# A change to a kernel

A Trainium2 kernel in raw Bass. Each change is traced through the code before it is run; then its result is given, and at the end why.

## The inputs

From the reference program:

~~~python
D_MODEL = 1024
BATCH = 1
SEQ = 1024
DEPTH = 2
GRID_W = 64
CTX_LEN = 256
MIX_WIDTH = 2 * D_MODEL
S5_WIDTH = MIX_WIDTH // 2
RG_WIDTH = MIX_WIDTH - S5_WIDTH
IN_WIDTH_EVEN = 2 * S5_WIDTH + 2 * RG_WIDTH
S5_GROUP = 16
S5_GROUPS = S5_WIDTH // S5_GROUP
S5_STATE = 64
S5_CHUNK = 128
RG_HEADS = 4
RG_HEAD_DIM = RG_WIDTH // RG_HEADS
RG_C = 8.0
CONV_W = 4
ML_WIDTH = MIX_WIDTH
IN_WIDTH_ODD = 2 * ML_WIDTH
ML_HEADS = 4
ML_HEAD_DIM = ML_WIDTH // ML_HEADS
ML_QKV_BLOCK = 4
ML_CHUNK = 64
EPS = 1e-6
kernel_name = 'hybrid_s5_rglru_mlstm_prefix_dit'
~~~

The reference program's inputs, by name, type and shape:

~~~text
x: float32 [1, 1024, 1024]
c: float32 [1, 1024]
ctx: float32 [1, 256, 1024]
c_ctx: float32 [1024]
norm_g: float32 [2, 1024]
mod_w: float32 [2, 1024, 3072]
mod_b: float32 [2, 3072]
final_g: float32 [1024]
e_w_in: float32 [1, 1024, 4096]
e_w_out: float32 [1, 2048, 1024]
s5_a_re: float32 [1, 2, 64, 64]
s5_a_im: float32 [1, 2, 64, 64]
s5_log_dt: float32 [1, 2, 64]
s5_b_re: float32 [1, 2, 64, 64, 16]
s5_b_im: float32 [1, 2, 64, 64, 16]
s5_c_re: float32 [1, 2, 64, 16, 64]
s5_c_im: float32 [1, 2, 64, 16, 64]
s5_d: float32 [1, 1024]
s5_glu_w: float32 [1, 1024, 1024]
s5_glu_b: float32 [1, 1024]
rg_conv_w: float32 [1, 4, 1024]
rg_conv_b: float32 [1, 1024]
rg_wa: float32 [1, 2, 4, 256, 256]
rg_ba: float32 [1, 2, 1024]
rg_wx: float32 [1, 2, 4, 256, 256]
rg_bx: float32 [1, 2, 1024]
rg_lam: float32 [1, 2, 1024]
o_w_in: float32 [1, 1024, 4096]
o_w_out: float32 [1, 2048, 1024]
ml_conv_w: float32 [1, 4, 2048]
ml_conv_b: float32 [1, 2048]
ml_wq: float32 [1, 512, 4, 4]
ml_wk: float32 [1, 512, 4, 4]
ml_wv: float32 [1, 512, 4, 4]
ml_w_if: float32 [1, 2, 3, 2048, 8]
ml_b_if: float32 [1, 2, 8]
ml_norm_g: float32 [1, 2048]
ml_skip: float32 [1, 2048]
~~~

## The kernel

This version passes the check below. Parts that the changes do not touch are left out, as marked.

~~~python
import math
from contextlib import ExitStack
import concourse.bass as bass
import concourse.mybir as mybir
F32 = mybir.dt.float32
F32R = mybir.dt.float32r
ALU = mybir.AluOpType
ACT = mybir.ActivationFunctionType
AX = mybir.AxisListType
P = 128
BANK = 512
D = 1024
DT = D // P
CTX, LAT = 256, 1024
TOK = CTX + LAT
# ... lines 16 to 19 left out
G, ST, HC = 64, 64, 16
# ... lines 21 to 27 left out
PARTS = [(0, 0), (0, 1), (1, 0)]
# ... lines 29 to 31 left out
MH, MD = 4, 512
HT_ = MD // P
NBLK = TOK // P
CBLK = CTX // P
LBLK = LAT // P
# ... lines 37 to 70 left out
def build(nc, A, out):
    with ExitStack() as ctx:
# ... lines 73 to 80 left out
        def sem(name):
            name = lineage(name)[0]
            if name not in sems:
                sems[name] = ctx.enter_context(nc.semaphore(name))
            return sems[name]
        def past(name, n):
            return sem(name), n + lineage(name)[1]
# ... lines 88 to 91 left out
        def mm(o, lhsT, rhs, k, n):
            return nc.tensor.matmul(o, lhsT, rhs, start=(k == 0), stop=(k == n - 1))
        AR0 = -(-nc.sbuf_base // 32) * 32
        AR = sb("arena", 47520)
        ps = ctx.enter_context(nc.psum_tensor("ps", [P, 8, BANK], F32))
# ... lines 97 to 101 left out
        HT = at(HTo, DT * TOK).rearrange("p (k t) -> p k t", k=DT)
# ... lines 103 to 105 left out
        PV = sb("param_cols", 384)
# ... lines 107 to 113 left out
        ident = sb("ident", 128)
        ones = sb("ones", 128)
        cols = sb("const_cols", 4)
        lamc = sb("rg_decay", 32)
        W0 = -(-nc.sbuf_base // 32) * 32
        W = sb("weights", 2048)
        Wv = W[:, :].rearrange("p (s k n) -> p s k n", s=2, k=DT)
        GW0 = -(-nc.sbuf_base // 32) * 32
        GW = sb("weights2", 2048)
# ... lines 123 to 175 left out
        bn = rb(0, 2048).rearrange("p (r q h) -> p r q h", r=2, h=HC)
# ... lines 177 to 192 left out
        scanP = sb("s5_scan_tmp", 256)
# ... lines 194 to 242 left out
        W4 = scanP[:, 0:192].rearrange("p (m t o) -> p m t o", m=3, o=4)
# ... lines 244 to 259 left out
        HL = over("h_full", DT * TOK, AR0 + 4 * XTo, F32)[:, :].rearrange("p (k t) -> p k t", k=DT)
# ... lines 261 to 263 left out
        ow_out = A["o_w_out"][0].rearrange("(h k p) (m n) -> h m p k n", p=P, n=P, h=MH)
        row = [at(1280 * n, TOK)[0:64] for n in range(8)]
        rLI, rLF, rA, rB, rC, rM, rRes, rO = row
        gs1 = MODv[:, 1, 16:24]
# ... lines 268 to 277 stand in the diff
        YB = SM[:, 0:400].rearrange("p (d j i h) -> p d j i h", d=2, j=QB, i=NBLK)
        TB = SM[:, 400:440].rearrange("p (d h j) -> p d h j", d=2, h=MH)
        TR = SM[0:64, 440:480].rearrange("p (d h j) -> p d h j", d=2, h=MH)
        cmask = SM[:, 480:992].rearrange("p (d c) -> p d c", d=2)
        YBh = SM[:, 992:1072].rearrange("p (d q i) -> p d q i", d=2, q=NQ)
        cE = SM[:, 1072:1152].rearrange("p (d q i) -> p d q i", d=2, q=NQ)
        nX = SM[:, 1152:1160].rearrange("p (d q) -> p d q", d=2)
        bst = SM[:, 1160:1172].rearrange("p (j n) -> p j n", j=2)
        bmask2 = SM[:, 1208:1336].rearrange("p (b o) -> p b o", o=4)
        EMT = PV[:, 320:384].rearrange("p (j d h) -> p j d h", j=LBLK, d=2)
        EMh = scanP[:, 192:208].rearrange("p (j d) -> p j d", d=2)
        rden = scanP[:, 208:212].rearrange("p (j d) -> p j d", d=2)
        mv = scanP[:, 212:216].rearrange("p (j n) -> p j n", n=2)
        PH = alias("p_part0", 2 * NPC, 0, F32R).rearrange("p (z c) -> p z c", z=2)
        DC = alias("decays", 3584, 6656)
        XD = DC[:, 0:1536].rearrange("p (z c) -> p z c", z=2)
        F1 = DC[:, 1536:2560].rearrange("p (z d t) -> p z d t", z=2, d=2)
        Sp = DC[:, 2560:3584].rearrange("p (z c) -> p z c", z=2)
        XcR, XcH, XcL = [alias(n, 4 * TOK, o, t).rearrange("p (k t) -> p k t", k=4)
                         for n, o, t in (("xc_full", 15360, F32), ("xc_part0", 10240, F32R), ("xc_part1", 15360, F32R))]
        Vs_ = [alias(f"v_part{q}", 4 * TOK, 20480 + 5120 * q, F32R).rearrange("p (b e) -> p b e", b=NBLK) for q in range(2)]
        PR, PL = [alias(n, 2 * NPC, 30720, t).rearrange("p (z c) -> p z c", z=2) for n, t in (("p_full", F32), ("p_part1", F32R))]
        Ps = (PH, PL)
        Qs = [alias(f"q_part{q}", 2048, 37376 + 2048 * q, F32R).rearrange("p (z k t) -> p z k t", z=2, k=4) for q in range(2)]
        Xb = alias("xb_rows", 2 * LAT, 41472).rearrange("p (d t) -> p d t", d=2)
        Xm = alias("xm_tiles", 2 * TOK, 43520).rearrange("p (s t) -> p s t", s=2)
        Zt, Bt = [W[:, 1024 * q:1024 * q + 1024].rearrange("p (k t) -> p k t", k=4) for q in range(2)]
        Hb = GW[:, 0:1024].rearrange("p (j e) -> p j e", j=2)
        CR, CH, CL = [over(n, 512, GW0 + 4 * o, t)[:, :].rearrange("p (k c) -> p k c", k=4)
                      for n, o, t in (("qk_map_full", 1536, F32), ("qk_map_part0", 1024, F32R), ("qk_map_part1", 1536, F32R))]
        Cs, Xs = (CH, CL), (XcH, XcL)
        BDv = [A12[:, P * q:P * q + P] for q in range(2)]
        def pair_pieces(q, p):
            J0 = CBLK + 2 * q
            if p == 0:
                return [(I, d, 0, QW) for I in range(2) for d in range(2)]
            if 2 * p == J0:
                return [(J0, 0, 0, QW), (J0 + 1, 1, 0, QW), (J0 + 1, 0, P, P), (J0, 1, 0, P)]
            return [(I, int(I > J0), 0, QW) for I in (2 * p, 2 * p + 1)]
        PAIR_AT, PIECE_AT = [], []
# ... lines 318 to 375 left out
        def _(sp):
# ... lines 377 to 498 left out
            def decay_rows(i):
                for d in range(2):
                    sp.dma_start(Xb[:, d], bcast_row(i + MH * d)).then_inc(sem("xb_in"), 16)
            def mixing_rows(i, q):
                for o, src in ((Zt, z_d), (Bt, b_d)):
                    sp.dma_start(o, src[bass.ds(4 * i, 4), :, QW * q:QW * q + QW].rearrange("k p t -> p k t")).then_inc(sem("zt_in"), 16)
            def store_mixed(i, q):
                sp.wait_ge(*past("mix", 4 * i + (q + 1)))
                sp.dma_start(mx_d[bass.ds(4 * i, 4), :, QW * q:QW * q + QW].rearrange("k p t -> p k t"), Zt).then_inc(sem("mx_stored"), 16)
            def after_mixed(i, q):
                store_mixed(i, q)
                sp.wait_ge(*past("mx_stored", 64 * i + (16 * q + 16)))
# ... lines 511 to 525 stand in the diff
                if not last:
                    column_rows(i + 1)
                    sp.wait_ge(*past("p_ready", 20 * i + 20))
                    decay_rows(i + 1)
                    after_mixed(i, 1)
                    after_mixed(i, 2)
# ... lines 532 to 580 left out
        def _(pe):
# ... lines 582 to 746 left out
            def mix(h, i, s):
                xs, low = ((AOs, "ao_low"), (BOs, "bo_low"))[h]
# ... lines 749 to 814 left out
                odd_inputs(i + 1, 0)
                gate_sums(i, 1)
# ... lines 817 to 864 stand in the diff
                    for d in range(2):
                        Is = sources(q, j, d)
                        for n, I in enumerate(Is):
# ... lines 868 to 903 stand in the diff
            pe.wait_ge(*past("xm_ev", MT))
            pe.wait_ge(*past("em_ready", 1))
            for j in range(LBLK):
                nc.tensor.transpose(ps[:, 5, 64 * j:64 * j + 64], rA[0:64, P * j:P * j + P], ident[0:64, 0:64])
            pe.wait_ge(*past("yr_ready", 1))
            for b in range(NBLK):
# ... lines 910 to 918 stand in the diff
                    for h in range(2):
                        nc.tensor.matmul(ps[:, 2 * (b % 4) + h], Mbs[x][b % 2][:, k], Wos[w][k][:, BANK * h:BANK * h + BANK], start=(k == 0 and n == 0), stop=False, skip_group_check=True)
            def block_residual(b):
                pe.wait_ge(*past(f"xb2_in{b % 2}", 16 * (b // 2) + 16))
                for k in range(DT):
                    last = nc.tensor.matmul(ps[:, 2 * (b % 4) + k // 4, P * (k % 4):P * (k % 4) + P], Xt2[b % 2][:, k], ident[:, :], start=False, stop=(k % 4 == 3), skip_group_check=True)
                last.then_inc(sem("fin_mm"), 1)
            pe.wait_ge(*past("p_ready", 20 * MH))
            pe.wait_ge(*past("h_ev", 8 * MH - 1))
            for k in range(MT):
# ... lines 929 to 936 stand in the diff
                if b == 2:
                    pe.wait_ge(*past("h_ev", 8 * MH))
                if b == 3:
                    pe.wait_ge(*past("mx_ev", 8 * MH))
# ... lines 941 to 946 left out
        def _(act):
# ... lines 948 to 953 left out
            def norm(l):
# ... lines 955 to 957 left out
                for k in range(DT):
                    for w, (t0, n) in ((1, (0, CTX)), (0, (CTX, LAT))):
                        act.wait_ge(*past(f"nt_ready{l}", 2 * k + 2 - w))
                        o, i_ = (HT, HL)[l][:, k, t0:t0 + n], ntmp[l][k % 2][:, t0:t0 + n]
# ... lines 962 to 983 left out
            nc.scalar.activation(nat[:, 2, 1:2], nat[:, 2, 0:1], ACT.Exp).then_inc(sem("s5_dt"), 1)
# ... lines 985 to 1076 left out
            def high(o, x, name):
                nc.scalar.activation(o, x, ACT.Copy).then_inc(sem(name), 1)
# ... lines 1079 to 1113 left out
            def transposed(u):
                act.wait_ge(*past("bd_t", u + 1))
                nc.scalar.activation(BDT.rearrange("p m c -> p (m c)"), ps[:, 6, 0:3 * P], ACT.Copy).then_inc(sem("bdt_ready"), 1)
# ... lines 1117 to 1181 left out
            nc.scalar.activation(rA, rA, ACT.Exp, scale=-1.0).then_inc(sem("lf_exp"), 1)
            def high(o, x, name, scale=1.0):
                nc.scalar.activation(o, x, ACT.Copy, scale=scale).then_inc(sem(name), 1)
# ... lines 1185 to 1193 left out
            nc.scalar.activation(rA[0:32, 0:LAT], rM[0:32, CTX:TOK], ACT.Exp, scale=-1.0)
            nc.scalar.activation(rA[32:64, 0:LAT][:, ::-1], rM[32:64, CTX:TOK], ACT.Exp, scale=-1.0).then_inc(sem("em_ready"), 1)
            act.wait_ge(*past("xr_ready", 1))
# ... lines 1197 to 1213 stand in the diff
                act.wait_ge(*past("xd_ready", 4 * i + (q + 1)))
                if not (isinstance(i, int) and i == 0 and q < 2):
                    act.wait_ge(*past("p_ready", 20 * i + (5 * q - 5)))
                for d in range(2):
                    nc.scalar.activation(F1[:, z, d], Xb[:, d, QW * q:QW * q + QW], ACT.Exp, bias=nX[:, d, q:q + 1])
                o = 0
                for I, d, c0, w in pair_pieces(q, J0 // 2):
# ... lines 1221 to 1241 stand in the diff
            def block_high(b):
# ... lines 1243 to 1266 stand in the diff
                    for k in range(5):
# ... lines 1268 to 1274 stand in the diff
            head(MH - 1, True)
            for k in range(5, MT):
                out_weights_high(k)
            act.wait_ge(*past("mx_stored", 64 * MH))
            for b in range(LBLK):
# ... lines 1280 to 1284 left out
                nc.scalar.activation(fss[:, b % 4:b % 4 + 1], fss[:, b % 4:b % 4 + 1], ACT.Sqrt, bias=cols[:, 0:1], scale=1.0 / D).then_inc(sem("fin_rms"), 1)
# ... lines 1286 to 1288 left out
        def _(dve):
            V = nc.vector
            link_n = [0]
# ... lines 1292 to 1419 left out
            n0 = link_n[0]
# ... lines 1421 to 1475 left out
                def ilink(ins):
                    k[0] += 1
                    ins.then_inc(sem("dve_chain"), 1)
                    dve.wait_ge(*past("dve_chain", per * i + (n0 + k[0])))
# ... lines 1480 to 1545 left out
            def low(o, x, h, name):
                V.tensor_tensor(o, x, h.bitcast(F32), ALU.subtract).then_inc(sem(name), 1)
# ... lines 1548 to 1636 left out
            n0, per = link_n[0], 6
            with dve.Fori(0, MT // 2) as i:
                k = [0]
                def ilink(ins):
                    k[0] += 1
                    ins.then_inc(sem("dve_chain"), 1)
                    dve.wait_ge(*past("dve_chain", per * i + (n0 + k[0])))
# ... lines 1644 to 1700 left out
            for q in range(QB - 1):
                for d in range(2):
# ... lines 1703 to 1707 left out
                    for I in done:
                        if runs and runs[-1][-1] == I - 1:
                            runs[-1].append(I)
                        else:
                            runs.append([I])
                    for r in runs:
# ... lines 1714 to 1720 stand in the diff
                dve.wait_ge(*past("c_high", i + 1))
                low(CL, CR, CH, "c_low")
                for k in range(4):
                    dve.wait_ge(*past("xc_high", 4 * i + (k + 1)))
                    low(XcL[:, k], XcR[:, k], XcH[:, k], "xc_low")
# ... lines 1726 to 1731 left out
            def block_low(b):
                dve.wait_ge(*past("mb_high", b + 1))
                low(MbL[b % 2], MbR[b % 2], MbH[b % 2], "mb_low")
            def out_weights_split(k0, k1):
                out_weights_gated(k0)
                for k in range(k0, k1):
                    if k + 1 < k1:
# ... lines 1739 to 1744 stand in the diff
                def ilink(ins):
# ... lines 1746 to 1844 stand in the diff
                    dve.wait_ge(*past("grow_in", 32))
# ... lines 1846 to 1868 stand in the diff
                r = fss[:, b % 4:b % 4 + 1]
                link(V.reciprocal(r, r))
# ... lines 1871 to 1874 left out
        def _(pool):
            GP = nc.gpsimd
            GP.memset(ident[:, :], 0.0).then_inc(sem("consts"), 1)
            GP.memset(ones[:, :], 1.0).then_inc(sem("consts"), 1)
            GP.memset(cols[:, :], EPS).then_inc(sem("consts"), 1)
# ... lines 1880 to 1964 left out
            with pool.Fori(0, MT // 2) as i:
                for s in range(2):
                    for z, kind in enumerate(("xm", "z")):
# ... lines 1968 to 1973 left out
                        GP.tensor_tensor(WXs[z][:, 1], Wv[:, z], WXs[z][:, 0].bitcast(F32), ALU.subtract).then_inc(sem(f"{kind}_split"), 1)
# ... lines 1975 to 1982 left out
            GP.memset(cmask, 0.0).then_inc(sem("cm"), 1)
            GP.memset(bmask2, 1.0).then_inc(sem("bm2"), 1)
            pool.wait_ge(*past("cm", 1))
            GP.affine_select(out=cmask[:, 0, 0:P], in_=cmask[:, 0, 0:P], compare_op=ALU.is_ge, fill=-1e30, base=0, pattern=[[1, P]], channel_multiplier=-1).then_inc(sem("cm"), 1)
            GP.affine_select(out=cmask[:, 1, P:2 * P], in_=cmask[:, 1, P:2 * P], compare_op=ALU.is_ge, fill=-1e30, base=0, pattern=[[-1, P]], channel_multiplier=1).then_inc(sem("cm"), 1)
            pool.wait_ge(*past("bm2", 1))
# ... lines 1989 to 2000 stand in the diff
                pool.wait_ge(*past("xb_in", 32 * i + 32))
                if not (isinstance(i, int) and i == 0 and q < 2):
                    pool.wait_ge(*past("p_ready", 20 * i + (5 * q - 5)))
                o = 0
                for I, d, c0, w in pair_pieces(q, J0 // 2):
                    m0 = P if w == P and d == 1 else 0
                    last = GP.tensor_tensor(XD[:, q % 2, o:o + w], Xb[:, d, QW * q + c0:QW * q + c0 + w], cmask[:, d, m0:m0 + w], ALU.add)
                    o += w
                last.then_inc(sem("xd_ready"), 1)
            def sum_up(i, q):
                z = q % 2
                n = 9 * q
                for p in range(NPR):
                    a, b = PAIR_AT[q][p]
                    pool.wait_ge(*past("p_ready", 20 * i + (5 * q + p + 1)))
                    if p == 0:
                        if not (isinstance(i, int) and i == 0 and q < 2):
                            pool.wait_ge(*past("pv_mm", 8 * i + (2 * q - 2)))
                        GP.tensor_tensor(Sp[:, z], PR[:, z, a:a + 2 * QW], PR[:, z, a + 2 * QW:b], ALU.add).then_inc(sem("sums"), 1)
# ... lines 2020 to 2023 left out
                    else:
                        d = pair_pieces(q, p)[0][1]
                        adds = ((QW * d, QW * d + QW, a), (QW * d, QW * d + QW, a + QW))
                    for s0, s1, o in adds:
# ... lines 2028 to 2046 stand in the diff
    import concourse.bacc as bacc
    from concourse import mybir as _mybir
# ... lines 2049 to 2058 left out
~~~

## The check

Each version is built for the chip and then run in the instruction-level simulator with its race detector on. The run must end, and the outputs must be finite and agree with the reference within bounds. A version can fail by a data race, a semaphore race, a deadlock, NaN or inf, wrong values, a read of memory that it has not written, or a refusal by the build. The simulator fills memory that was never written with NaN and refuses most reads of bytes that still belong to an earlier tile.

## Change 1, to the kernel above

~~~diff
--- before.py
+++ after.py
@@ -268,10 +268,23 @@
         NQ, QW, QB = 4, 2 * P, 1 + LAT // (2 * P)
         NPC = 26 * P
         NPR = NBLK // 2
-        LO = 40
-        QS = (12, 14, 21, 28)
-        SS = (16, 23, 30, 35)
-        QV = (12, 14, 16, 18)
+        NLO = 3
+        SLOTS = [("q", q, h) for q in range(2) for h in range(2)] + [("v", 0)]
+        for p in range(NPR):
+            SLOTS += [("v", p + 1), ("s", 0, p)]
+        SLOTS += [("q", 2, 0), ("q", 2, 1)]
+        for p in range(NPR):
+            SLOTS += [("v", p + 6), ("s", 1, p)]
+        SLOTS += [("v", 11), ("q", 3, 0), ("q", 3, 1)] + [("s", q, p) for q in (2, 3) for p in range(NPR)]
+        LO = len(SLOTS)
+        SLOT_AT = {x: n for n, x in enumerate(SLOTS)}
+        EVICTED = {x: sum(y[0] != "s" for y in SLOTS[:n + 1]) for n, x in enumerate(SLOTS)}
+        LOB = (0, 1, 7)
+        assert LO == 40 and [x for x in SLOTS if x[0] == "s"] == [("s", q, p) for q in range(NQ) for p in range(NPR)]
+        def slot_bank(*x):
+            return ps[:, LOB[SLOT_AT[x] % NLO]]
+        def slot_done(i, *x):
+            return LO * i + (SLOT_AT[x] + 1)
         def alias(name, n, o, dtype=F32):
             return over(name, n, AR0 + 4 * o, dtype)[:, :]
         SM = alias("att_small", 1440, 46080)
@@ -511,15 +524,15 @@
                 mixing_rows(i, q + 1)
             def head(i, last):
                 for k in (2, 3):
-                    sp.wait_ge(*past("lo_mm", LO * i + 3 * (k - 1)))
+                    sp.wait_ge(*past("lo_mm", slot_done(i, "v", 3 * k - 4)))
                     value_rows(i, k)
                 if not (isinstance(i, int) and i == 0):
                     store_mixed(i - 1, 3)
                     sp.wait_ge(*past("mx_stored", 64 * i))
                     mixing_rows(i, 0)
                 if not last:
-                    sp.wait_ge(*past("lo_mm", LO * i + 12))
                     for k in range(2):
+                        sp.wait_ge(*past("lo_mm", slot_done(i, "v", 3 * k + 8)))
                         value_rows(i + 1, k)
                 after_mixed(i, 0)
                 sp.wait_ge(*past("lo_mm", LO * i + LO))
@@ -817,48 +830,49 @@
             odd_inputs(MT // 2 - 1, 1)
             gate_sums(MT // 2 - 1, 0)
             gate_sums(MT // 2 - 1, 1)
-            def slot(i, c):
-                n = c - 2
-                vq = [x for a, w in ((0, 12), (12, 2), (14, 2), (21, 2), (28, 2)) for x in range(a, a + w)]
-                if n < 0:
-                    if not (isinstance(i, int) and i == 0):
-                        pe.wait_ge(*past("p_ready", 20 * i + (n + 1)))
-                elif n in vq:
-                    pe.wait_ge(*past("vq_ev", 20 * i + (vq.index(n) + 1)))
-                else:
-                    pe.wait_ge(*past("p_ready", 20 * i + ([x for x in range(LO) if x not in vq].index(n) + 1)))
-                return ps[:, c % 2]
-            def values(i):
-                for k in range(4):
+            def slot(i, *x):
+                c = SLOT_AT[x]
+                n, i_ = (c - NLO, i) if c >= NLO else (max(m for m in range(LO) if m % NLO == c), i - 1)
+                if not (c < NLO and isinstance(i, int) and i == 0):
+                    y = SLOTS[n]
+                    if y[0] == "s":
+                        pe.wait_ge(*past("p_ready", 20 * i_ + (NPR * y[1] + y[2] + 1)))
+                    else:
+                        pe.wait_ge(*past("vq_ev", 20 * i_ + EVICTED[y]))
+                return slot_bank(*x)
+            def value(i, n):
+                k, c = n // 3, n % 3
+                if c == 0:
                     pe.wait_ge(*past("bdv_ready", 4 * i + (k + 1)))
                     pe.wait_ge(*past(f"xm_in{k % 2}", 32 * i + (16 * (k // 2) + 16)))
-                    for c in range(3):
-                        o = slot(i, 3 * k + c)
-                        for b in range(4 * c, min(4 * c + 4, NBLK)):
-                            last = mm(o[:, P * (b % 4):P * (b % 4) + P], Xm[:, k % 2, P * b:P * b + P], BDv[k % 2], 0, 1)
-                        last.then_inc(sem("lo_mm"), 1)
+                o = slot(i, "v", n)
+                for b in range(4 * c, min(4 * c + 4, NBLK)):
+                    last = mm(o[:, P * (b % 4):P * (b % 4) + P], Xm[:, k % 2, P * b:P * b + P], BDv[k % 2], 0, 1)
+                last.then_inc(sem("lo_mm"), 1)
             def queries(i, q):
                 pe.wait_ge(*past("c_low", i + 1))
                 for h in range(2):
-                    o = slot(i, QS[q] + h)
+                    o = slot(i, "q", q, h)
                     for k in (2 * h, 2 * h + 1):
                         pe.wait_ge(*past("xc_low", 4 * i + (k + 1)))
                         for n, (a, b) in enumerate(PARTS):
                             last = mm(o[:, QW * (k % 2):QW * (k % 2) + QW], Cs[a][:, k], Xs[b][:, k, CTX + QW * q:CTX + QW * q + QW], n, 3)
                     last.then_inc(sem("lo_mm"), 1)
-            def scores(i, q):
-                pe.wait_ge(*past("vq_ev", 20 * i + (QV[q] - 2 * (q > 1) + 2 + 2 * (q > 1))))
-                for p in range(NPR):
-                    o = slot(i, SS[q] + p)
-                    for j in range(2):
-                        I = 2 * p + j
-                        for k in range(4):
-                            for n, (a, b) in enumerate(PARTS):
-                                last = mm(o[:, QW * j:QW * j + QW], Xs[a][:, k, P * I:P * I + P], Qs[b][:, q % 2, k], 3 * k + n, 12)
-                    last.then_inc(sem("lo_mm"), 1)
+            def score(i, q, p):
+                if p == 0:
+                    pe.wait_ge(*past("vq_ev", 20 * i + EVICTED["q", q, 1]))
+                o = slot(i, "s", q, p)
+                for j in range(2):
+                    I = 2 * p + j
+                    for k in range(4):
+                        for n, (a, b) in enumerate(PARTS):
+                            last = mm(o[:, QW * j:QW * j + QW], Xs[a][:, k, P * I:P * I + P], Qs[b][:, q % 2, k], 3 * k + n, 12)
+                last.then_inc(sem("lo_mm"), 1)
             def weighted(i, q):
                 u0 = isinstance(i, int) and i == 0 and q == 0
                 pe.wait_ge(*past("pl_ready", 20 * i + (5 * q + 5)))
+                if q == 0:
+                    pe.wait_ge(*past("vq_ev", 20 * i + EVICTED["v", 11]))
                 for j in range(2):
                     if not u0:
                         pe.wait_ge(*past("h_ev", 8 * i + (2 * q + j - 1)))
@@ -868,36 +882,46 @@
                             c = PIECE_AT[q][I, d] + P * j
                             for m, (a, b) in enumerate(PARTS):
                                 mm(ps[:, 2 + 2 * j + d], Ps[a][:, q % 2, c:c + P], Vs_[b][:, I], 3 * n + m, 3 * len(Is))
-                    if not u0:
-                        pe.wait_ge(*past("mx_ev", 8 * i + (2 * q + j - 1)))
+                    if j == 1:
+                        pe.wait_ge(*past("rd_ready", 8 * i + (2 * q + 1)))
+                    elif not u0:
+                        pe.wait_ge(*past("mx_ev", 8 * i + 2 * q))
                     for d in range(2):
                         c = QW * d + P * j
-                        last = mm(ps[:, 6 + j, d:d + 1], Sp[:, q % 2, c:c + P], ones[:, 0:1], 0, 1)
+                        last = mm(ps[:, 6, 2 * j + d:2 * j + d + 1], Sp[:, q % 2, c:c + P], ones[:, 0:1], 0, 1)
                     last.then_inc(sem("pv_mm"), 1)
-            def transposed(i, q):
+            def transposed(i, q, j):
+                pe.wait_ge(*past("hn_ready", 8 * i + (2 * q + j + 1)))
+                if j == 1:
+                    pe.wait_ge(*past("mx_ev", 8 * i + (2 * q + 1)))
+                for k in range(4):
+                    last = nc.tensor.transpose(ps[:, 6, P * k:P * k + P], Hb[:, j, P * k:P * k + P], ident[:, :])
+                last.then_inc(sem("h_t"), 1)
+            def head(i, last_head):
+                value(i, 0)
+                for p in range(NPR):
+                    value(i, p + 1)
+                    score(i, 0, p)
+                    if p in (2, 4) and not (isinstance(i, int) and i == 0):
+                        transposed(i - 1, 3, p // 2 - 1)
+                queries(i, 2)
+                for p in range(NPR):
+                    value(i, p + 6)
+                    score(i, 1, p)
+                value(i, 11)
+                queries(i, 3)
+                weighted(i, 0)
+                for q in (2, 3):
+                    for p in range(NPR):
+                        score(i, q, p)
+                        if p in (2, 4):
+                            transposed(i, q - 2, p // 2 - 1)
+                    weighted(i, q - 1)
+                if not last_head:
+                    queries(i + 1, 0)
+                    queries(i + 1, 1)
                 for j in range(2):
-                    pe.wait_ge(*past("hn_ready", 8 * i + (2 * q + j + 1)))
-                    for k in range(4):
-                        last = nc.tensor.transpose(ps[:, 6 + j, P * k:P * k + P], Hb[:, j, P * k:P * k + P], ident[:, :])
-                    last.then_inc(sem("h_t"), 1)
-            def head(i):
-                values(i)
-                queries(i, 0)
-                queries(i, 1)
-                scores(i, 0)
-                if not (isinstance(i, int) and i == 0):
-                    transposed(i - 1, 3)
-                queries(i, 2)
-                scores(i, 1)
-                weighted(i, 0)
-                queries(i, 3)
-                scores(i, 2)
-                transposed(i, 0)
-                weighted(i, 1)
-                scores(i, 3)
-                transposed(i, 1)
-                weighted(i, 2)
-                transposed(i, 2)
+                    transposed(i, 2, j)
                 weighted(i, 3)
             pe.wait_ge(*past("rows_ready", 2))
             pe.wait_ge(*past("z_ev", MT))
@@ -910,9 +934,12 @@
                 nc.tensor.transpose(psf[:, 2 * BANK + 64 * b:2 * BANK + 64 * b + 64], rB[0:64, P * b:P * b + P], ident[0:64, 0:64])
             pe.wait_ge(*past("tr_ready", 1))
             mm(ps[:, 4, 0:40], ones[0:64, :], TR.rearrange("p d h j -> p (d h j)"), 0, 1).then_inc(sem("rows_t"), 1)
-            head(0)
-            with pe.Fori(1, MH) as i:
-                head(i)
+            queries(0, 0)
+            queries(0, 1)
+            head(0, False)
+            with pe.Fori(1, MH - 1) as i:
+                head(i, False)
+            head(MH - 1, True)
             def block_sums(b, k):
                 pe.wait_ge(*past("mb_low", b + 1))
                 for n, (x, w) in enumerate(PARTS):
@@ -929,8 +956,8 @@
                 pe.wait_ge(*past("wo_low", k + 1))
                 for b in range(2):
                     block_sums(b, k)
-                if k == 3:
-                    transposed(MH - 1, 3)
+                if k in (2, 4):
+                    transposed(MH - 1, 3, k // 2 - 1)
             for b in range(2):
                 block_residual(b)
             for b in range(2, LBLK):
@@ -1197,17 +1224,16 @@
             for d in range(2):
                 act.dma_start(xr_d[MH * d:MH * d + MH, :], rO[32 * d:32 * d + MH, 0:LAT]).then_inc(sem("xr_stored"), 16)
             act.wait_ge(*past("xr_stored", 32))
-            def values_high(i):
-                for n in range(12):
-                    k, c = n // 3, n % 3
-                    bs = slice(4 * c, min(4 * c + 4, NBLK))
-                    w = P * (bs.stop - bs.start)
-                    act.wait_ge(*past("lo_mm", LO * i + (n + 1)))
-                    high(Vs_[0][:, bs, P * k:P * k + P], ps[:, n % 2, 0:w].rearrange("p (b c) -> p b c", c=P), "vq_high")
+            def value_high(i, n):
+                k, c = n // 3, n % 3
+                bs = slice(4 * c, min(4 * c + 4, NBLK))
+                w = P * (bs.stop - bs.start)
+                act.wait_ge(*past("lo_mm", slot_done(i, "v", n)))
+                high(Vs_[0][:, bs, P * k:P * k + P], slot_bank("v", n)[:, 0:w].rearrange("p (b c) -> p b c", c=P), "vq_high")
             def queries_high(i, q):
                 for h in range(2):
-                    act.wait_ge(*past("lo_mm", LO * i + (QS[q] + h + 1)))
-                    high(Qs[0][:, q % 2, 2 * h:2 * h + 2].rearrange("p k t -> p (k t)"), ps[:, (QS[q] + h) % 2], "vq_high", MD ** -0.5)
+                    act.wait_ge(*past("lo_mm", slot_done(i, "q", q, h)))
+                    high(Qs[0][:, q % 2, 2 * h:2 * h + 2].rearrange("p k t -> p (k t)"), slot_bank("q", q, h), "vq_high", MD ** -0.5)
             def decays(i, q):
                 J0 = CBLK + 2 * q
                 z = q % 2
@@ -1221,21 +1247,27 @@
                     last = nc.scalar.activation(XD[:, z, o:o + w], XD[:, z, o:o + w], ACT.Exp, bias=YBh[:, d, q, I:I + 1])
                     o += w
                 last.then_inc(sem("f1_ready"), 1)
-            def weights_high(i, q):
-                for p in range(NPR):
-                    act.wait_ge(*past("p_ready", 20 * i + (5 * q + p + 1)))
-                    if p == 0 and not (isinstance(i, int) and i == 0 and q < 2):
-                        act.wait_ge(*past("pv_mm", 8 * i + (2 * q - 2)))
-                    a, b = PAIR_AT[q][p]
-                    high(PH[:, q % 2, a:b], PR[:, q % 2, a:b], "ph_ready")
-            def heads_out(i, q):
-                for j in range(2):
-                    act.wait_ge(*past("rd_ready", 8 * i + (2 * q + j + 1)))
-                    if not (isinstance(i, int) and i == 0 and q == 0):
-                        act.wait_ge(*past("h_t", 8 * i + (2 * q + j - 1)))
-                    nc.scalar.activation(Hb[:, j], ps[:, 2 + 2 * j], ACT.Copy, scale=rden[:, j, 0:1]).then_inc(sem("hf_ready"), 1)
-                act.wait_ge(*past("mv_ready", 4 * i + (q + 1)))
-                nc.scalar.activation(mv[:, :, 1], mv[:, :, 1], ACT.Sqrt, bias=cols[:, 0:1]).then_inc(sem("sd_ready"), 1)
+            def weights_high(i, q, p):
+                act.wait_ge(*past("p_ready", 20 * i + (5 * q + p + 1)))
+                if p == 0 and not (isinstance(i, int) and i == 0 and q < 2):
+                    act.wait_ge(*past("pv_mm", 8 * i + (2 * q - 2)))
+                a, b = PAIR_AT[q][p]
+                high(PH[:, q % 2, a:b], PR[:, q % 2, a:b], "ph_ready")
+            def head_out(i, q, j):
+                act.wait_ge(*past("rd_ready", 8 * i + (2 * q + j + 1)))
+                if not (isinstance(i, int) and i == 0 and q == 0):
+                    act.wait_ge(*past("h_t", 8 * i + (2 * q + j - 1)))
+                nc.scalar.activation(Hb[:, j], ps[:, 2 + 2 * j], ACT.Copy, scale=rden[:, j, 0:1]).then_inc(sem("hf_ready"), 1)
+                if j == 1:
+                    act.wait_ge(*past("mv_ready", 4 * i + (q + 1)))
+                    nc.scalar.activation(mv[:, :, 1], mv[:, :, 1], ACT.Sqrt, bias=cols[:, 0:1]).then_inc(sem("sd_ready"), 1)
+            def first_queries(i):
+                queries_high(i, 0)
+                queries_high(i, 1)
+                act.wait_ge(*past("ce_ready", i + 1))
+                nc.scalar.activation(cE, cE, ACT.Exp).then_inc(sem("cx_ready"), 1)
+                decays(i, 0)
+                decays(i, 1)
             def out_weights_high(k):
                 act.wait_ge(*past("wo_gated", k + 1))
                 high(WoH[k], WoR[k], "wo_high")
@@ -1243,24 +1275,26 @@
                 act.wait_ge(*past(f"mb_in{b % 2}", 16 * (b // 2) + 16))
                 high(MbH[b % 2], MbR[b % 2], "mb_high")
             def head(i, last):
-                values_high(i)
-                queries_high(i, 0)
-                queries_high(i, 1)
-                act.wait_ge(*past("ce_ready", i + 1))
-                nc.scalar.activation(cE, cE, ACT.Exp).then_inc(sem("cx_ready"), 1)
-                decays(i, 0)
-                decays(i, 1)
-                weights_high(i, 0)
+                value_high(i, 0)
+                value_high(i, 1)
+                for p in range(NPR - 1):
+                    value_high(i, p + 2)
+                    weights_high(i, 0, p)
                 queries_high(i, 2)
+                weights_high(i, 0, NPR - 1)
                 decays(i, 2)
-                weights_high(i, 1)
-                heads_out(i, 0)
+                value_high(i, 6)
+                for p in range(NPR):
+                    value_high(i, p + 7)
+                    weights_high(i, 1, p)
                 queries_high(i, 3)
                 decays(i, 3)
-                weights_high(i, 2)
-                heads_out(i, 1)
-                weights_high(i, 3)
-                heads_out(i, 2)
+                for q in (0, 1):
+                    head_out(i, q, 0)
+                    head_out(i, q, 1)
+                    for p in range(NPR):
+                        weights_high(i, q + 2, p)
+                head_out(i, 2, 0)
                 if not last:
                     columns_high(i + 1)
                 else:
@@ -1268,7 +1302,12 @@
                         out_weights_high(k)
                     for b in range(2):
                         block_high(b)
-                heads_out(i, 3)
+                head_out(i, 2, 1)
+                if not last:
+                    first_queries(i + 1)
+                head_out(i, 3, 0)
+                head_out(i, 3, 1)
+            first_queries(0)
             head(0, False)
             with act.Fori(1, MH - 1) as i:
                 head(i, False)
@@ -1714,7 +1753,7 @@
                         sl = slice(r[0], r[-1] + 1)
                         last = V.tensor_tensor(YB[:, d, J1, sl], YB[:, d, J0, sl], t.unsqueeze(1).to_broadcast([P, len(r), MH]), ALU.add)
                 link(last)
-            n0, per = link_n[0], 18
+            n0, per = link_n[0], 16
             def low(o, x, h, name):
                 V.tensor_tensor(o, x, h.bitcast(F32), ALU.subtract).then_inc(sem(name), 1)
             def columns_low(i):
@@ -1739,6 +1778,29 @@
                         out_weights_gated(k + 1)
                     out_weights_low(k)
             columns_low(0)
+            def query_low(i, q, h):
+                dve.wait_ge(*past("vq_high", 20 * i + EVICTED["q", q, h]))
+                o, hi = (Qs[x][:, q % 2, 2 * h:2 * h + 2].rearrange("p k t -> p (k t)") for x in (1, 0))
+                V.scalar_tensor_tensor(out=o, in0=slot_bank("q", q, h), scalar=MD ** -0.5, in1=hi.bitcast(F32), op0=ALU.mult, op1=ALU.subtract).then_inc(sem("vq_ev"), 1)
+            def first_queries(i):
+                for q in range(2):
+                    for h in range(2):
+                        query_low(i, q, h)
+                dve.wait_ge(*past("xb_in", 32 * i + 32))
+                dve.wait_ge(*past("f1_ready", 4 * i))
+                for d in range(2):
+                    ref = Xb[:, d, (QW - 1) * d::QW]
+                    V.tensor_scalar(nX[:, d], ref, -1.0, None, ALU.mult)
+                    last = V.tensor_copy(YBh[:, d], YB[:, d, 1:QB, :, bass.ds(i, 1)].rearrange("p q i o -> p q (i o)"))
+                last.then_inc(sem("tables"), 1)
+                dve.wait_ge(*past("tables", 2 * i + 1))
+                for d in range(2):
+                    ref = Xb[:, d, (QW - 1) * d::QW]
+                    last = V.tensor_tensor(cE[:, d], YBh[:, d], ref.unsqueeze(2).to_broadcast([P, NQ, NBLK]), ALU.add)
+                last.then_inc(sem("tables"), 1)
+                dve.wait_ge(*past("tables", 2 * i + 2))
+                V.tensor_scalar(cE, cE, 0.0, None, ALU.min).then_inc(sem("ce_ready"), 1)
+            first_queries(0)
             def head(i, last_head):
                 k_ = [0]
                 first = isinstance(i, int) and i == 0
@@ -1746,99 +1808,87 @@
                     k_[0] += 1
                     ins.then_inc(sem("dve_chain"), 1)
                     dve.wait_ge(*past("dve_chain", per * i + (n0 + k_[0])))
-                def values_low():
-                    for n in range(12):
-                        k, c = n // 3, n % 3
-                        bs = slice(4 * c, min(4 * c + 4, NBLK))
-                        w = P * (bs.stop - bs.start)
-                        dve.wait_ge(*past("vq_high", 20 * i + (n + 1)))
-                        low(Vs_[1][:, bs, P * k:P * k + P], ps[:, n % 2, 0:w].rearrange("p (b c) -> p b c", c=P), Vs_[0][:, bs, P * k:P * k + P], "vq_ev")
-                def queries_low(q):
-                    for h in range(2):
-                        dve.wait_ge(*past("vq_high", 20 * i + (QV[q] + h + 1)))
-                        o, hi = (Qs[x][:, q % 2, 2 * h:2 * h + 2].rearrange("p k t -> p (k t)") for x in (1, 0))
-                        V.scalar_tensor_tensor(out=o, in0=ps[:, (QS[q] + h) % 2], scalar=MD ** -0.5, in1=hi.bitcast(F32), op0=ALU.mult, op1=ALU.subtract).then_inc(sem("vq_ev"), 1)
-                def decay_tables():
-                    dve.wait_ge(*past("xb_in", 32 * i + 32))
-                    dve.wait_ge(*past("f1_ready", 4 * i))
-                    for d in range(2):
-                        ref = Xb[:, d, (QW - 1) * d::QW]
-                        V.tensor_scalar(nX[:, d], ref, -1.0, None, ALU.mult)
-                        last = V.tensor_copy(YBh[:, d], YB[:, d, 1:QB, :, bass.ds(i, 1)].rearrange("p q i o -> p q (i o)"))
-                    V.tensor_copy(EMh, EMT[:, :, :, bass.ds(i, 1)].rearrange("p j d o -> p j (d o)"))
-                    ilink(last)
-                    for d in range(2):
-                        ref = Xb[:, d, (QW - 1) * d::QW]
-                        last = V.tensor_tensor(cE[:, d], YBh[:, d], ref.unsqueeze(2).to_broadcast([P, NQ, NBLK]), ALU.add)
-                    ilink(last)
-                    V.tensor_scalar(cE, cE, 0.0, None, ALU.min).then_inc(sem("ce_ready"), 1)
+                def value_low(n):
+                    k, c = n // 3, n % 3
+                    bs = slice(4 * c, min(4 * c + 4, NBLK))
+                    w = P * (bs.stop - bs.start)
+                    dve.wait_ge(*past("vq_high", 20 * i + EVICTED["v", n]))
+                    low(Vs_[1][:, bs, P * k:P * k + P], slot_bank("v", n)[:, 0:w].rearrange("p (b c) -> p b c", c=P), Vs_[0][:, bs, P * k:P * k + P], "vq_ev")
                 def weights_low(q, p):
                     a, b = PAIR_AT[q][p]
                     dve.wait_ge(*past("ph_ready", 20 * i + (5 * q + p + 1)))
                     dve.wait_ge(*past("sums", 36 * i + (9 * q + 2 * p + 1)))
                     low(PL[:, q % 2, a:b], PR[:, q % 2, a:b], PH[:, q % 2, a:b], "pl_ready")
-                def weigh(q):
+                def weigh(q, p):
                     z = q % 2
-                    dve.wait_ge(*past("f1_ready", 4 * i + (q + 1)))
-                    if q == 0:
-                        dve.wait_ge(*past("cx_ready", i + 1))
-                    for p in range(NPR):
-                        c = SS[q] + p
-                        dve.wait_ge(*past("lo_mm", LO * i + (c + 1)))
-                        if p == 0 and not (first and q < 2):
-                            dve.wait_ge(*past("pv_mm", 8 * i + (2 * q - 2)))
-                        x = 0
-                        for I, d, c0, w in pair_pieces(q, p):
-                            o = PIECE_AT[q][I, d] + c0
-                            s_ = ps[:, c % 2, QW * (I % 2) + c0:QW * (I % 2) + c0 + w]
-                            if 2 * p == CBLK + 2 * q:
-                                last = V.tensor_tensor(PR[:, z, o:o + w], s_, XD[:, z, x:x + w], ALU.mult)
-                            else:
-                                last = V.scalar_tensor_tensor(out=PR[:, z, o:o + w], in0=s_, scalar=cE[:, d, q, I:I + 1], in1=F1[:, z, d], op0=ALU.mult, op1=ALU.mult)
-                            x += w
-                        last.then_inc(sem("p_ready"), 1)
-                        if p:
-                            weights_low(q, p - 1)
-                    weights_low(q, NPR - 1)
-                def heads_out(q):
-                    for j in range(2):
-                        dve.wait_ge(*past("pv_mm", 8 * i + (2 * q + j + 1)))
-                        den = ps[:, 6 + j, 0:2]
-                        ilink(V.tensor_tensor(rden[:, j], den, EMh[:, 2 * q + j], ALU.max))
-                        ilink(V.scalar_tensor_tensor(out=rden[:, j], in0=den, scalar=-1.0, in1=rden[:, j], op0=ALU.mult, op1=ALU.max))
-                        V.reciprocal(rden[:, j], rden[:, j]).then_inc(sem("rd_ready"), 1)
-                        dve.wait_ge(*past("hf_ready", 8 * i + (2 * q + j + 1)))
-                        V.scalar_tensor_tensor(out=Hb[:, j], in0=ps[:, 3 + 2 * j], scalar=rden[:, j, 1:2], in1=Hb[:, j],
-                                               op0=ALU.mult, op1=ALU.add).then_inc(sem("h_ev"), 1)
-                        dve.wait_ge(*past("h_ev", 8 * i + (2 * q + j + 1)))
-                        V.bn_stats(bst[:, j], Hb[:, j]).then_inc(sem("bn"), 1)
-                        dve.wait_ge(*past("bn", 8 * i + (2 * q + j + 1)))
-                        V.tensor_copy(scanP[:, 216:217], bst[:, j, 0:1])
-                        last = V.bn_aggr(mv[:, j], bst[:, j])
+                    if p == 0:
+                        dve.wait_ge(*past("f1_ready", 4 * i + (q + 1)))
+                        if q == 0:
+                            dve.wait_ge(*past("cx_ready", i + 1))
+                    dve.wait_ge(*past("lo_mm", slot_done(i, "s", q, p)))
+                    if p == 0 and not (first and q < 2):
+                        dve.wait_ge(*past("pv_mm", 8 * i + (2 * q - 2)))
+                    x = 0
+                    for I, d, c0, w in pair_pieces(q, p):
+                        o = PIECE_AT[q][I, d] + c0
+                        s_ = slot_bank("s", q, p)[:, QW * (I % 2) + c0:QW * (I % 2) + c0 + w]
+                        if 2 * p == CBLK + 2 * q:
+                            last = V.tensor_tensor(PR[:, z, o:o + w], s_, XD[:, z, x:x + w], ALU.mult)
+                        else:
+                            last = V.scalar_tensor_tensor(out=PR[:, z, o:o + w], in0=s_, scalar=cE[:, d, q, I:I + 1], in1=F1[:, z, d], op0=ALU.mult, op1=ALU.mult)
+                        x += w
+                    last.then_inc(sem("p_ready"), 1)
+                    if p:
+                        weights_low(q, p - 1)
+                def head_out(q, j):
+                    dve.wait_ge(*past("pv_mm", 8 * i + (2 * q + j + 1)))
+                    den = ps[:, 6, 2 * j:2 * j + 2]
+                    ilink(V.tensor_tensor(rden[:, j], den, EMh[:, 2 * q + j], ALU.max))
+                    ilink(V.scalar_tensor_tensor(out=rden[:, j], in0=den, scalar=-1.0, in1=rden[:, j], op0=ALU.mult, op1=ALU.max))
+                    V.reciprocal(rden[:, j], rden[:, j]).then_inc(sem("rd_ready"), 1)
+                    dve.wait_ge(*past("hf_ready", 8 * i + (2 * q + j + 1)))
+                    V.scalar_tensor_tensor(out=Hb[:, j], in0=ps[:, 3 + 2 * j], scalar=rden[:, j, 1:2], in1=Hb[:, j],
+                                           op0=ALU.mult, op1=ALU.add).then_inc(sem("h_ev"), 1)
+                    dve.wait_ge(*past("h_ev", 8 * i + (2 * q + j + 1)))
+                    V.bn_stats(bst[:, j], Hb[:, j]).then_inc(sem("bn"), 1)
+                    dve.wait_ge(*past("bn", 8 * i + (2 * q + j + 1)))
+                    V.tensor_copy(scanP[:, 216:217], bst[:, j, 0:1])
+                    last = V.bn_aggr(mv[:, j], bst[:, j])
+                    if j == 0:
+                        return
                     last.then_inc(sem("mv_ready"), 1)
                     dve.wait_ge(*past("sd_ready", 4 * i + (q + 1)))
-                    rec = V.reciprocal(mv[:, :, 1], mv[:, :, 1])
-                    rec.then_inc(sem("rs"), 1)
+                    V.reciprocal(mv[:, :, 1], mv[:, :, 1]).then_inc(sem("rs"), 1)
                     dve.wait_ge(*past("rs", 4 * i + (q + 1)))
                     for j in range(2):
                         V.tensor_scalar(Hb[:, j], Hb[:, j], mv[:, j, 0:1], mv[:, j, 1:2], ALU.subtract, ALU.mult).then_inc(sem("hn_ready"), 1)
-                values_low()
-                queries_low(0)
-                queries_low(1)
-                decay_tables()
-                weigh(0)
                 if not first:
-                    mixed(i - 1, 3)
-                queries_low(2)
-                weigh(1)
-                heads_out(0)
-                queries_low(3)
-                weigh(2)
-                mixed(i, 0)
-                heads_out(1)
-                weigh(3)
-                mixed(i, 1)
-                heads_out(2)
+                    V.tensor_copy(EMh, EMT[:, :, :, bass.ds(i, 1)].rearrange("p j d o -> p j (d o)"))
+                value_low(0)
+                for p in range(NPR):
+                    value_low(p + 1)
+                    weigh(0, p)
+                    if p in (2, 4) and not first:
+                        mixed(i - 1, 3, p // 2 - 1)
+                weights_low(0, NPR - 1)
+                for h in range(2):
+                    query_low(i, 2, h)
+                for p in range(NPR):
+                    value_low(p + 6)
+                    weigh(1, p)
+                value_low(11)
+                weights_low(1, NPR - 1)
+                for h in range(2):
+                    query_low(i, 3, h)
+                for q in (0, 1):
+                    head_out(q, 0)
+                    head_out(q, 1)
+                    for p in range(NPR):
+                        weigh(q + 2, p)
+                        if p in (2, 4):
+                            mixed(i, q, p // 2 - 1)
+                    weights_low(q + 2, NPR - 1)
+                head_out(2, 0)
                 if not last_head:
                     columns_low(i + 1)
                 else:
@@ -1846,23 +1896,31 @@
                     out_weights_split(0, 5)
                     for b in range(2):
                         block_low(b)
-                mixed(i, 2)
-                heads_out(3)
+                head_out(2, 1)
+                if not last_head:
+                    first_queries(i + 1)
+                for j in range(2):
+                    mixed(i, 2, j)
+                head_out(3, 0)
+                head_out(3, 1)
                 assert k_[0] == per, k_
-            def mixed(i, q):
-                dve.wait_ge(*past("zt_in", 128 * i + (32 * q + 32)))
-                for j in range(2):
-                    dve.wait_ge(*past("h_t", 8 * i + (2 * q + j + 1)))
-                    z = Zt[:, :, P * j:P * j + P]
-                    V.tensor_tensor(z, ps[:, 6 + j].rearrange("p (k t) -> p k t", k=4), z, ALU.mult).then_inc(sem("mx_ev"), 1)
-                dve.wait_ge(*past("mx_ev", 8 * i + (2 * q + 2)))
-                V.tensor_tensor(Zt, Zt, Bt, ALU.add).then_inc(sem("mix"), 1)
+            def mixed(i, q, j):
+                if j == 0:
+                    dve.wait_ge(*past("zt_in", 128 * i + (32 * q + 32)))
+                dve.wait_ge(*past("h_t", 8 * i + (2 * q + j + 1)))
+                z = Zt[:, :, P * j:P * j + P]
+                V.tensor_tensor(z, ps[:, 6].rearrange("p (k t) -> p k t", k=4), z, ALU.mult).then_inc(sem("mx_ev"), 1)
+                if j == 1:
+                    dve.wait_ge(*past("mx_ev", 8 * i + (2 * q + 2)))
+                    V.tensor_tensor(Zt, Zt, Bt, ALU.add).then_inc(sem("mix"), 1)
+            V.tensor_copy(EMh, EMT[:, :, :, 0])
             head(0, False)
             with dve.Fori(1, MH - 1) as i:
                 head(i, False)
             head(MH - 1, True)
             link_n[0] = n0 + per * MH
-            mixed(MH - 1, 3)
+            for j in range(2):
+                mixed(MH - 1, 3, j)
             out_weights_split(5, MT)
             for b in range(LBLK):
                 dve.wait_ge(*past("fin_rms", b + 1))
@@ -1989,12 +2047,13 @@
             GP.affine_select(out=bmask2, in_=bmask2, compare_op=ALU.is_ge, fill=0.0, base=0, pattern=[[-4, 32], [0, 4]], channel_multiplier=1).then_inc(sem("bm2"), 1)
             pool.wait_ge(*past("bm2", 2))
             GP.affine_select(out=bmask2, in_=bmask2, compare_op=ALU.is_ge, fill=0.0, base=3, pattern=[[4, 32], [0, 4]], channel_multiplier=-1).then_inc(sem("bm2"), 1)
-            def value_weights(i):
+            def value_weight(i, k):
                 pool.wait_ge(*past("bm2", 3))
-                for k in range(4):
-                    if k >= 2 or not (isinstance(i, int) and i == 0):
-                        pool.wait_ge(*past("lo_mm", LO * i + 3 * (k - 1) if k >= 2 else LO * i + (3 * k + 9 - LO)))
-                    GP.tensor_tensor(BDv[k % 2].rearrange("p (b o) -> p b o", o=4), bmask2, W4[:, 2, bass.ds(4 * i + k, 1)].to_broadcast([P, 32, 4]), ALU.mult).then_inc(sem("bdv_ready"), 1)
+                if k >= 2:
+                    pool.wait_ge(*past("lo_mm", slot_done(i, "v", 3 * k - 4)))
+                elif not (isinstance(i, int) and i == 0):
+                    pool.wait_ge(*past("lo_mm", slot_done(i - 1, "v", 3 * k + 8)))
+                GP.tensor_tensor(BDv[k % 2].rearrange("p (b o) -> p b o", o=4), bmask2, W4[:, 2, bass.ds(4 * i + k, 1)].to_broadcast([P, 32, 4]), ALU.mult).then_inc(sem("bdv_ready"), 1)
             def masked(i, q):
                 J0 = CBLK + 2 * q
                 pool.wait_ge(*past("cm", 3))
@@ -2028,19 +2087,28 @@
                         pool.wait_ge(*past("sums", 36 * i + n))
                         GP.tensor_tensor(Sp[:, z, s0:s1], Sp[:, z, s0:s1], PR[:, z, o:o + s1 - s0], ALU.add).then_inc(sem("sums"), 1)
                         n += 1
-            def head(i):
-                value_weights(i)
-                masked(i, 0)
-                masked(i, 1)
+            def first_blocks(i):
+                for k in range(2):
+                    value_weight(i, k)
+                for q in range(2):
+                    masked(i, q)
+            def head(i, last):
+                value_weight(i, 2)
                 sum_up(i, 0)
+                value_weight(i, 3)
                 masked(i, 2)
                 sum_up(i, 1)
                 masked(i, 3)
                 sum_up(i, 2)
                 sum_up(i, 3)
-            head(0)
-            with pool.Fori(1, MH) as i:
-                head(i)
+                if not last:
+                    first_blocks(i + 1)
+            pool.wait_ge(*past("rows_t", 1))
+            first_blocks(0)
+            head(0, False)
+            with pool.Fori(1, MH - 1) as i:
+                head(i, False)
+            head(MH - 1, True)
 _OUT = "out_0_dram"
 def kernel(**inputs):
     import numpy as np
~~~

### Trace

1. Hunks in order.
 - Constants: `SLOTS`, `SLOT_AT`, `EVICTED`, and `LOB = (0, 1, 7)`, so three rotating PSUM banks replace two.
 - SP: waits on `lo_mm` before `value_rows`.
 - PE: `slot`, `value`, `queries`, `score`. `weighted` and `transposed` move from banks 6 and 7 to bank 6 alone. The head is interleaved, and queries 0 and 1 of the next head are hoisted.
 - PE tail: `transposed(MH - 1, 3, ...)` at k = 2 and 4.
 - ACT: per-block evictions, `head_out(i, q, j)`, `first_queries`.
 - DVE: `per` goes from 18 to 16; new semaphore `tables`; `EMh` copied at head start; `mixed(i, q, j)`.
 - Pool: `value_weight(i, k)`, `first_blocks`, a wait on `rows_t`.

2. Slot table. q0 and q1 take 0-3 and v0 takes 4. v1,s00 to v5,s04 take 5-14. q2 takes 15,16. v6,s10 to v10,s14 take 17-26. v11 is 27, q3 is 28,29, s2 and s3 are 30-39. The total is 40, as asserted. PE issues in this order: `queries(0, 0)`, `queries(0, 1)`, `value(i, 0)`, the pairs, `queries(i, 2)`, the pairs, v11, q3, then scores. `lo_mm` therefore matches `slot_done`.

3. Does the bank rotation break at the head edge, since 40 mod 3 is 1? Slot 39 uses bank 0, 37 bank 1, 38 bank 7. For c = 0,1,2 the `max(...)` picks 39, 37, 38, giving `p_ready` 20(i-1)+20, +18, +19. These are the real last users. For c = 3 in head 0, n = 0 waits `vq_ev` 1. Middle: slot 19 (v7) waits for slot 16 (q21), `EVICTED` = 4+6+2-0 counted directly: q 4, v0-v5 6, q2 2, so 12. DVE's twelfth `vq_ev` is `query_low(i, 2, 1)`. Last: slot 39 waits for slot 36, s(3,1), `p_ready` 20i+17. All agree.

4. `vq_high` on ACT: q00-q11, v0, v1, v2-v5, q2, v6, v7-v11, q3. That is 4+6+2+6+2 = 20 in `EVICTED` order. DVE has the same order. v11 has `EVICTED` 18, which `weighted(i, 0)` waits for, so all of `Vs_` is complete.

5. Bank 6 is now shared by denominators (columns 0:2 and 2:4) and by transposes. Can PE write it while DVE reads it? For j = 0, PE waits `mx_ev` 8i+2q, after both previous `mixed` reads. For j = 1 it waits `rd_ready` 8i+2q+1; the reciprocal follows both reads of `den` in order. `transposed` j = 0 waits `hn_ready` 8i+2q+1, after both denominator reads. j = 1 waits `mx_ev` 8i+2q+1. The Trainium skill's PSUM page says any two engines on one bank and quadrant at once collide; every handover here has a semaphore.

6. Does `start` of the second denominator destroy the first? It clears bits, not data, and the first was read before. Each denominator is a single matmul, so nothing accumulates.

7. Deadlock inside the first loop. ACT does v(p+2) before `weights_high(i, 0, p)`. v2 is slot 7 and needs slot 4. v3, slot 9, needs slot 6, s00, evicted by `weigh(0, 0)`, which needs no ACT work beyond the decays. DVE's `weights_low(0, 0)` sits in `weigh(0, 1)` after its `p_ready`. For p = 4, ACT first does q2: slots 15,16 need 12 and 13, evicted before `weigh(0, 4)`. PE's `transposed(i-1, 3, 1)` needs DVE `mixed` j = 0 after p = 2. It proceeds.

8. Second loop: `weigh(1, 4)` waits `ph_ready` of (1,3), behind ACT's v10, slot 25, which needs slot 22, s12. ACT's v11, slot 27, needs s13, already evicted. Pool's `value_weight(i, 3)` follows `sum_up(i, 0)`, needing only `p_ready` 20i+5, and v9 comes later. `decays(i, 2)` needs `masked(i, 2)` after the same sums. No cycle.

9. Head edge. PE finishes `weighted(i, 2)`, whose j = 1 needs `rd_ready` of `head_out(2, 0)`. DVE then does `columns_low(i + 1)`, `head_out(2, 1)`, `first_queries(i + 1)`, `mixed(i, 2, ...)`. PE's queries need `c_low`; q11 needs `vq_ev` 20(i+1)+1, which DVE reaches without any transpose. DVE's `xb_in` comes from SP after `after_mixed(i, 0)`, `lo_mm` 40i+40 and `p_ready` 20i+20, all behind it. ACT's `decays(i+1, 0)` needs Pool's `first_blocks(i+1)`, after `sum_up(i, 3)`. Then `mixed(i, 2)` meets `transposed(i, 2, j)`. It closes.

10. Early table overwrite? `first_queries(i+1)` waits `f1_ready` 4i+4, so ACT has read `nX` and `YBh`; `cE` readers are earlier on DVE and covered by its own `dve_chain` and `tables` waits before the write, or ACT's exp already covered by `cx_ready`. `tables` rises by 2 per head, waits 2i+1 and 2i+2, one incrementing engine. `EMh` stays until `head_out(3, 1)` is done and is then copied; head 0 has the copy from `EMT[:, :, :, 0]`, shape [P, 8, 2]. Its first reader follows many waits on later DVE work.

11. F1 and XD for the next head: thresholds 20(i+1)-5 = 20i+15 and 20i+20 cover `weigh(2)` and `weigh(3)`. `Qs` slot 0 is rewritten for q2 after `lo_mm` 16, past all s0; for q0 of the next head past all scores. `Vs_` of the next head is written after v0's `lo_mm`, behind `weighted(i, 3)` on PE, whose matmuls complete in order.

12. `BDv` and `Xm`: k = 2 waits v2, k = 3 waits v5, next head's 0 and 1 wait v8 and v11. These are the last users of each half.

13. Pool at the start: XD at 6656-8192 overlies `rM` and `rRes`. Does earlier `masked(0, 0)` overwrite live rows? The new wait on `rows_t` follows PE's row transposes and `em_ready`; `xb_in` follows the stores of `rO`. The printed readers are covered.

14. `dve_chain`: eight `head_out` calls with two `ilink` each give 16 = `per`; the table links left for `tables`.

15. Bank 7 now has its first use at slot 2 with no wait in head 0. The earlier evictions of bank 7 are in lines left out; `rows_ready`, `z_ev`, `xm_ev` and `yr_ready` stand before it on PE.

16. Tail: `p_ready` 80 frees banks 0, 1 and 7, `h_ev` 31 frees 2 and 3. `transposed(3, 0)` at k = 2 and (3, 1) at k = 4 need `wo_low` only up to 5, given by `out_weights_split(0, 5)`. DVE's split from 5 comes after both `mixed` calls. Block 3 (banks 6, 7) waits `mx_ev` 32. The last head's output-weight work now precedes `head_out(2, 1)`; its buffers are in left-out lines.

17. No fault follows from the printed lines. The riskiest new access is the shared bank 6, closed by `rd_ready` 8i+2q+1 and by the `mx_ev` wait in `transposed`. What remains is unseen: bank 7's earlier user and the output-weight aliases. The forecast is a pass.

Verdict before the run: it passes the check (chance of passing: 82 in 100).

### Result

The version passed the check. It also gave the right result on a Trainium2 chip.

## Why change 1 passed

A near version failed with a data race:

~~~text
RaceCondition: Single-core race (core 0)
WRITE(decays_71) without proper synchronization with prior op READ(arena) which is Activation instruction #673, but this WRITE is only synchronized with Activation instructions through #667.
Prior Instruction I-8712 : ACT Activation wait:S[s5_dt]>=18 out=[dt.float32@arena_set+2560:[[47520, 32], [1, 1024]]] in=[dt.float32@arena_set+6656:[[47520, 32], [1, 1024]], 0, -1, 0] func=ActivationFunctionType.Exp 
Current Instruction I-12912 :  PL TensorTensor wait:S[eo_w0]>=160 out=[dt.float32@decays_71_set:[[3584, 128], [1, 256]]] in=[dt.float32@xb_rows_81_set:[[2048, 128], [1, 256]], dt.float32@att_small_69_set+480:[[1440, 128], [1, 256]]] op=AluOpType.add 
~~~

From that version to this one:

~~~diff
--- before.py
+++ after.py
@@ -872,4 +872,6 @@
                 u0 = isinstance(i, int) and i == 0 and q == 0
                 pe.wait_ge(*past("pl_ready", 20 * i + (5 * q + 5)))
+                if q == 0:
+                    pe.wait_ge(*past("vq_ev", 20 * i + EVICTED["v", 11]))
                 for j in range(2):
                     if not u0:
@@ -2102,4 +2104,5 @@
                 if not last:
                     first_blocks(i + 1)
+            pool.wait_ge(*past("rows_t", 1))
             first_blocks(0)
             head(0, False)
~~~

The easy place to break was Pool's start. `XD` is `DC[:, 0:1536]` at arena 6656, and `rM` (row 5, 6400 to 7680) overlaps it. `masked(0, 0)` writes `XD`, while ACT's `nc.scalar.activation(rA[0:32, 0:LAT], rM[0:32, CTX:TOK], ACT.Exp, scale=-1.0)` reads 6400 + 256 = 6656 and writes row 2 at 2560. Those are exactly the operands of I-8712 in the near version's message; I-12912 is the add into `decays_71` at 0.

Before the change, `value_weights(0)` ran first, and its k = 2 block waited for `lo_mm` 3. PE reaches that only after `em_ready`, so `masked` was ordered behind the exponentials. `first_blocks(0)` keeps only k = 0 and 1, which have no `lo_mm` wait in head 0. The `xb_in` wait did not supply the order, as the message shows: the write was synchronized only through Activation #667, and the read is #673.

The passing version adds `pool.wait_ge(*past("rows_t", 1))`. ACT raises `em_ready` on the second exponential, behind the first on its strict FIFO queue; PE waits for it, does the transposes and raises `rows_t`. The deciding rule, that a write over aliased bytes must be ordered after the earlier read, comes from the message.

The trace in hindsight. The forecast was right. Step 13 decided it: it asked about `XD` over `rM` and closed on `rows_t` through `em_ready`. Two side claims are false. Step 7: `weigh(0, 0)` "needs no ACT work beyond the decays"; it also waits `cx_ready` i + 1, raised by ACT's exponential of `cE`. Step 8: `sum_up(i, 0)` "needing only `p_ready` 20i+5"; for i of 1 or more it also waits `pv_mm` 8i - 2, besides its own `sums`. Neither makes a cycle. Steps 15 and 16 left bank 7's earlier user and the output-weight aliases to left-out lines, and step 13's remark on `xb_in` rested on them too; the pass settles these for the simulator's check, and the chip run shows only a right result there.

To carry over. When work on one engine is hoisted ahead of a block that waited on another engine, list which earlier readers of the aliased bytes that wait covered, and find the wait that now orders the first hoisted write after them.
